# A change to a kernel

A Trainium2 kernel in raw Bass. Each change is traced through the code before it is run; then its result is given, and at the end why.

## The inputs

From the reference program:

~~~python
D_MODEL = 1024
BATCH = 1
SEQ = 256
DEPTH = 2
HEAD_DIM = 64
N_Q_HEADS = 8
N_KV_HEADS = 2
GQA_GROUP = N_Q_HEADS // N_KV_HEADS
ATTN_WIDTH = N_Q_HEADS * HEAD_DIM
KV_WIDTH = N_KV_HEADS * HEAD_DIM
N_CONV_GROUPS = 8
CONV_WIDTH = N_CONV_GROUPS * HEAD_DIM
MIX_WIDTH = ATTN_WIDTH + CONV_WIDTH
CONV_K = 3
WINDOW = 128
BLOCK = 128
D_FF = 2816
NORM_EPS = 1e-6
Q_END = ATTN_WIDTH
K_END = Q_END + KV_WIDTH
V_END = K_END + KV_WIDTH
CB_END = V_END + CONV_WIDTH
CC_END = CB_END + CONV_WIDTH
CH_END = CC_END + CONV_WIDTH
IN_WIDTH = CH_END
DEPTH_2 = 1
N_META = 16
GRID_W = 64
EPS = 1e-6
MLA_HEADS = 8
MLA_NOPE = 128
MLA_ROPE = 64
MLA_V = 128
MLA_Q_RANK = 256
MLA_KV_RANK = 256
MLA_WIDTH = MLA_HEADS * MLA_V
ROPE_BASE = 10000.0
Q_BLOCK = 128
NA_HEADS = 16
NA_HEAD_DIM = 64
NA_WIDTH = NA_HEADS * NA_HEAD_DIM
NA_WIN_R = 8
NA_WIN_C = 16
D_INNER = MLA_WIDTH + NA_WIDTH
IN_SIZES = (MLA_Q_RANK, MLA_KV_RANK, MLA_ROPE, MLA_WIDTH, NA_WIDTH, NA_WIDTH, NA_WIDTH, NA_WIDTH)
def setup_inputs(seed=0):
    out = dict(first_inputs(seed))
    for name, value in second_inputs(seed + 1).items():
        if name != "x":
            out[name + "_2"] = value
    return out
def setup_inputs(seed=0):
    import zlib
    import numpy as np
    out = dict(_drawn_inputs(seed))
    spreads = {}
    factors = {'attn_sink': 4.513,
     'norm_w_2': 6.012,
     'q_lat_norm_w_2': 8.0,
     'kv_lat_norm_w_2': 8.0,
     'mla_qn_w_2': 8.0,
     'mla_qpe_w_2': 8.0,
     'mla_kn_w_2': 8.0,
     'mla_kpe_w_2': 8.0,
     'na_q_norm_w_2': 8.0,
     'na_k_norm_w_2': 8.0,
     'na_meta_bias_2': 3.65}
    for name, (base, spread) in spreads.items():
        noise = np.random.default_rng([zlib.crc32(name.encode()), seed]).standard_normal(out[name].shape)
        drawn = base * np.exp(spread * noise) if base else spread * noise
        out[name] = jnp.asarray(drawn.astype(out[name].dtype))
    for name, factor in factors.items():
        out[name] = (out[name] * factor).astype(out[name].dtype)
    return out
~~~

## The kernel

This version passes the check below. Parts that the changes do not touch are left out, as marked.

~~~python
from contextlib import ExitStack
import numpy as np
import concourse.bass as bass
from concourse import mybir
F32 = mybir.dt.float32
F32R = mybir.dt.float32r
ACT = mybir.ActivationFunctionType
ALU = mybir.AluOpType
AX_X = mybir.AxisListType.X
P = 128
D = 1024
KT = D // P
T = 256
META = 16
TM = T + META
LAYERS = 2
FF = 2816
FT = FF // P
EPS = 1e-6
MASKED = -1e30
HEADS, HD, BLK = 8, 64, 128
QT = HEADS * HD // P
CT = 4
MH, MN, MR = 8, 128, 64
NH = 16
GW, WR, WC = 64, 4, 16
QC, KC = 32, 40
HS = TM + 48
KW = KC * WR
# ... lines 30 to 33 left out
SLOTS = 4
# ... lines 35 to 46 left out
        self.pieces, self.start, self.before, self.w8, self.cols = pieces, start, before, w8, cols
# ... lines 48 to 51 left out
def plan_layer():
    phases, before, w8 = {}, [0] * SLOTS, 0
    for name, pieces, start, cols in (
        ("gu1", GU, 0, PT8), ("dn1", DN, 0, PTD), ("qkv", QKV, 0, PT8), ("conv", CONV, 0, PT8),
        ("wout", WOUT, CONV % SLOTS, PT8), ("gu2", GU, 0, PT8), ("dn2", DN, 0, PTD),
    ):
        phases[name] = Phase(pieces, start, list(before), w8, cols)
        before = [b + u for b, u in zip(before, slot_uses(pieces, start))]
        if cols == PT8:
# ... lines 61 to 86 left out
CONV_ORDER = [(0, 0), (0, 1), (0, 2), (1, 0), (1, 1), (1, 2), (2, 0), (2, 1), (3, 0), (3, 1), (2, 2), (3, 2)]
MIX_ORDER = [0, QT, 1, QT + 1, 2, 3, QT + 2, QT + 3]
# ... lines 89 to 94 left out
TOKENS = {"kv": TM, "kpe": TM, "ql": T, "kn": TM, "qn": T, "qpe": T, "naq": T, "nak": TM, "gate": T}
# ... lines 96 to 101 left out
def build(nc, xT, metaT, w8, wd, small, mats, btab, rope, colmask, metabias, relbias, out):
    with ExitStack() as ctx:
        def sem(name):
            return ctx.enter_context(nc.semaphore(name))
        def sb(name, shape, dt=F32, stack=ctx):
            return stack.enter_context(nc.sbuf_tensor(name, shape, dt))
# ... lines 108 to 122 left out
        pr_all = sb("probs", [P, 4 * TM])
        PT = sb("probs_T", [P, 4, 3 * BLK])
        S, Pr = (a[:, 0:6 * BLK].rearrange("p (s c) -> p s c", s=2) for a in (s_all, pr_all))
        S4, Pr4 = (a[:].rearrange("p (s c) -> p s c", s=4) for a in (s_all, pr_all))
        Sn = s_all[:, 0:4 * NW].rearrange("p (s c) -> p s c", s=4)
        Prn = pr_all[:, 0:8 * BLK].rearrange("p (s c) -> p s c", s=4)
# ... lines 129 to 135 left out
        nm = sb("neg_max", [P, 2 * NH])
# ... lines 137 to 139 left out
        rec = sb("reciprocals", [P, 2 * NH])
        vmask = sb("meta_rows", [P, 1])
        fin = sb("final_gains", [P, 2 * KT])
        ident, ones64, rot = mat[:, 0, :], mat[:, 1, :], mat[:, 2, :]
        with ExitStack() as first:
            sb("g_hi_phase", [P, 48], F32, first)
            ghi = sb("g_hi", [P, FT, T], F32R, first)
            glo = sb("g_lo", [P, FT, T], F32R, first)
            bt = sb("btab_sb", [P, HEADS, 3 * BLK], F32, first)
            q32 = sb("q_32", [P, QT, T], F32, first)
            k32 = sb("k_32", [P, T], F32, first)
            v32 = sb("v_32", [P, 2, P], F32, first)
            cc32 = sb("conv_c", [P, T], F32, first)
            u = sb("conv_u", [P, T + 2], F32, first)
            ya = sb("conv_ya", [P, 2, T], F32, first)
            yb = sb("conv_yb", [P, T], F32, first)
# ... lines 156 to 161 stand in the diff
            ylo = sb("y_lo", [P, 16 * T], F32R, second)
            k_all = sb("k_heads", [P, 8 * NK], F32, second)
            kn = k_all[:, 0:8 * TM].rearrange("p (h c) -> p h c", h=8)
            kna = k_all[:].rearrange("p (h c) -> p h c", h=8)
            qn = sb("q_heads", [P, 8, T], F32, second)
            qp = sb("q_rope", [P, MH // 2, T], F32, second)
            V = sb("v_heads", [P, 3, D], F32, second)
# ... lines 169 to 179 left out
        KEYS = (0, BLK, TM - BLK)
        latw = {"kv": (0, TM, HS), "ql": (QL0, T, T)}
        bank = [ctx.enter_context(nc.psum_tensor(f"bank{i}", [P, 512], F32)) for i in range(8)]
        SCORE, SCORES, TRANS, OUT, SUM, XSUM = 4, (4, 5), (6, 7), 1, 7, 6
# ... lines 184 to 186 left out
        w_used = [sem(f"w_used{s}") for s in range(SLOTS)]
# ... lines 188 to 209 left out
        sc_done, nm_done, sink_set = sem("sc_done"), sem("nm_done"), sem("sink_set")
        exp_done, den_done, rec_done = sem("exp_done"), sem("den_done"), sem("rec_done")
        tr_done, pt_done, pv_done = sem("tr_done"), sem("pt_done"), sem("pv_done")
        pn_done = sem("pn_done")
# ... lines 214 to 239 left out
        STEPS0 = LAYERS * QT
        NA0 = U0 + 2 * MH
        PAIRS = NH // 2
        def wait_output(eng, outs, n):
            piece = outs[n][2]
            if ends_piece(outs, n):
                eng.wait_ge(w_used[piece % SLOTS], uses2(piece))
# ... lines 247 to 250 left out
        def conv_bank(jj, kind):
            return bank[2 if (jj, kind) == (CT - 2, 2) else (2, 3, 0)[kind]][:, 0:T]
        def score_bank(step, hh, mla):
            at = step % 2 * NW
            return bank[2 * (step % 2) + hh][:, 0:TM] if mla else bank[hh][:, at:at + NW]
        def key_window(b):
            return slice(0, NW) if b == 0 else slice(NK - NW, NK)
        def probs_window(v):
            at = 0 if v % 4 < 2 else NK - NW - EDGE
            return Prn[:, v % 4, at:at + NW]
# ... lines 261 to 266 stand in the diff
        def _(sp):
            for s in raw_full:
                sp.sem_inc(s, 16 * PRIME)
            def load_x(p):
                half = slice(p * KT // 2, (p + 1) * KT // 2)
                sp.dma_start(x[:, half, 0:T], xT[:, half]).then_inc(x_loaded[p], 16)
            def load(src, cols, slot, count):
                sp.wait_ge(lo_ready[slot], count - 1)
                sp.dma_start(raw[:, slot, 0:cols], src).then_inc(raw_full[slot], 16)
            def load_phase(name, l, ffn=None):
                ph = PHASES[name]
                def piece(i, j):
                    src = w8[l * W8_LAYER + (ph.w8 + i) + j * SLOTS] if ffn is None else \
                        wd[l * (2 * DN) + (ffn * DN + i) + j * SLOTS]
                    load(src, ph.cols, ph.slot(i), uses(name, i, l, j))
                if name == "conv":
                    for i, (jj, kind) in enumerate(CONV_ORDER):
                        load(w8[l * W8_LAYER + (ph.w8 + 3 * jj + kind)], ph.cols, ph.slot(i), uses(name, i, l))
                    return
                first = l == 0 and name == "gu1"
                if first:
# ... lines 288 to 292 left out
                with sp.Fori(int(first), ph.pieces // SLOTS) as j:
# ... lines 294 to 330 left out
        def _(pool):
# ... lines 332 to 343 left out
            def add_squares(q, weighted=False):
                for k in range(KT - 1):
                    pool.wait_ge(sq_done[k % 2], q * 4 + k // 2 + 1)
                    if weighted:
# ... lines 348 to 350 left out
                        pool.tensor_scalar(dst, sq[:, k % 2, 0:T], w6[:, k:k + 1], None, ALU.mult).then_inc(wsq_step, 1)
# ... lines 352 to 360 left out
            def final_gains():
                pool.tensor_tensor(g67, sml[:, 6 * KT:7 * KT], sml[:, 7 * KT:8 * KT], ALU.mult)
                pool.tensor_tensor(w6, sml[:, 6 * KT:7 * KT], sml[:, 6 * KT:7 * KT], ALU.mult).then_inc(fin_set, 1)
# ... lines 364 to 366 left out
            def meta_squares():
                pool.wait_ge(c_loaded, C_LOADS)
                pool.tensor_tensor(msq, xm, xm, ALU.mult).then_inc(msq_step, 1)
# ... lines 370 to 390 left out
            for l in range(LAYERS):
# ... lines 392 to 394 left out
                for jj in range(CT):
# ... lines 396 to 401 left out
                    for n, at in enumerate((yj, yb[:], yc[:])):
                        pool.tensor_scalar(at, u[:, 2 - n:T + 2 - n], tap[2 - n], None, ALU.mult).then_inc(y_step, 1)
# ... lines 404 to 408 left out
                    pool.tensor_tensor(yj, yj, rs[:, 0, 0:T], ALU.mult).then_inc(y_step, 1)
# ... lines 410 to 420 left out
            for step in range(NH):
# ... lines 422 to 430 left out
                for hh in range(2):
                    mask = cmask[:, b].unsqueeze(2).broadcast_to([P, KC, WR])
                    ins = pool.tensor_tensor(rel[:, s0 + hh, at:at + KW].rearrange("p (k r) -> p k r", r=WR),
                                             grid[:, hh, k0:k0 + KC], mask, ALU.add)
                    ins.then_inc(rel_ready, 1)
        @block.scalar
        def _(act):
# ... lines 438 to 440 left out
            def split(slot, cols, count, at=0):
                act.wait_ge(raw_full[slot], count * 16)
                act.wait_ge(w_used[slot], count - 1)
                act.activation(whi[:, slot, at:at + cols], raw[:, slot, 0:cols], ACT.Copy).then_inc(hi_ready[slot], 1)
            def split_ahead(name, nxt, l, i, j=0, last=True):
                ph, t = PHASES[name], i + LEAD
                if last and t >= ph.pieces:
                    n, t = PHASES[nxt], t - ph.pieces
                    split(n.slot(t), n.cols, uses(nxt, t, l + 1 if nxt == "gu1" else l), tile_at(nxt, t))
                else:
                    split(ph.slot(t), ph.cols, uses(name, t, l, j))
            def square(p, src):
                act.activation(sq[:, p, 0:src.shape[-1]], src, ACT.Square).then_inc(sq_done[p], 1)
            def rstd(total, slot, width, n, count):
                act.activation(lnv[:, slot, 0:n], total, ACT.Ln, scale=1.0 / width, bias=EPS).then_inc(ln_done, 1)
                act.wait_ge(ln_done, count)
                act.activation(rs[:, slot, 0:n], lnv[:, slot, 0:n], ACT.Exp, scale=-0.5).then_inc(rstd_done, 1)
            def final_norm():
# ... lines 459 to 461 left out
                act.activation(lnv[:, 0, 0:T], bank[SUM][:, 0:T], ACT.Ln, scale=1.0 / D, bias=EPS * EPS)\
                   .then_inc(ln_done, 1)
                act.wait_ge(ln_done, 7)
                act.activation(rs[:, 0, 0:T], lnv[:, 0, 0:T], ACT.Exp, scale=-0.5).then_inc(rstd_done, 1)
# ... lines 466 to 468 left out
                act.activation(lnv[:, 0, 0:T], bank[XSUM][:, 0:T], ACT.Ln, scale=1.0 / D, bias=EPS)\
                   .then_inc(ln_done, 1)
                act.wait_ge(ln_done, 8)
                act.activation(rs6, lnv[:, 0, 0:T], ACT.Exp, scale=-0.5).then_inc(rstd_done, 1)
# ... lines 473 to 516 left out
            def qkv(l):
                for i in range(LEAD):
                    split_ahead("qkv", "conv", l, i)
                for i in range(QKV - LEAD, QKV):
                    split_ahead("qkv", "conv", l, i)
            def exp_first(l, p):
# ... lines 523 to 531 stand in the diff
                       .then_inc(exp_done, 1)
            def pt_first(l, p):
                for hh in range(2):
                    u = 2 * p + hh
                    act.wait_ge(tr_done, l * HEADS + u + 1)
                    act.activation(PT[:, u % 4], bank[TRANS[hh]][:, 0:3 * BLK], ACT.Copy).then_inc(pt_done, 1)
# ... lines 538 to 540 left out
            def mix_high(l, jj):
                act.wait_ge(m_done, l * CT + jj + (1 + PRIME))
                act.activation(ghi[:, 4 + jj, :], m32[:, jj % 2], ACT.Copy).then_inc(mix_hi, 1)
            def conv(l):
                for i in range(CONV):
                    q, odd = divmod(i, 2)
                    if i == 2:
                        act.wait_ge(vt_done, l + 1)
                        act.activation(lnv[:, 0, T:TM], bank[OUT][:, T:TM], ACT.Ln, scale=1.0 / D, bias=EPS)\
                           .then_inc(ms_ln, 1)
                        act.activation(v32[:].rearrange("p t c -> p (t c)"), bank[OUT][:, 0:T], ACT.Copy)\
                           .then_inc(v_done, 1)
                        act.wait_ge(ms_ln, l + 1)
# ... lines 554 to 564 stand in the diff
                mix_high(l, CT - 1)
            def wout(l, q):
                for o in range(KT):
                    if o < KT - 1:
                        split_ahead("wout", "gu2", l, o)
# ... lines 570 to 582 left out
            def high_half(slot, half):
# ... lines 584 to 586 left out
                ins = act.activation(whi[:, slot, to + at:to + at + PT8 // 2], raw[:, slot, at:at + PT8 // 2], ACT.Copy)
                ins.then_inc(half_hi if half == 0 else hi_ready[slot], 1)
# ... lines 589 to 678 left out
            def mla_attention():
                for i in range(MH + 3):
# ... lines 681 to 685 left out
                    if 1 <= i <= MH:
                        for hh in range(2):
                            v = unit(0, i - 1, hh)
                            act.wait_ge(tr_done, U0 + v + 1)
                            act.activation(PT[:, v % 4], bank[4 + hh][:, 0:3 * BLK], ACT.Copy).then_inc(pt_done, 1)
# ... lines 691 to 694 left out
            def pair_gate(m):
                if m < 8:
                    act.wait_ge(w_used[(FILL0 + m) % SLOTS], uses2(FILL0 + m))
# ... lines 698 to 726 left out
        def _(dve):
            for s in (*lo_ready, *gate_scaled, *up_scaled, *g_mul, *x_ready, cc_done, u_done, m_done):
                dve.sem_inc(s, PRIME)
            def split(slot, cols, count, at=0):
                dve.wait_ge(hi_ready[slot], count)
                dve.tensor_tensor(wlo[:, slot, at:at + cols], raw[:, slot, 0:cols],
                                  whi[:, slot, at:at + cols].bitcast(F32), ALU.subtract).then_inc(lo_ready[slot], 1)
# ... lines 734 to 748 left out
            def final_norm():
# ... lines 750 to 753 left out
                for k in range(KT + 1):
                    if k < KT:
                        dve.scalar_tensor_tensor(out=h32[:, k % 4, 0:T], in0=x[:, k, 0:T], scalar=g67[:, k:k + 1],
                                                 in1=rs[:, 0, 0:T], op0=ALU.mult, op1=ALU.mult).then_inc(h32_done, 1)
                    if k > 0:
                        low(7, k - 1, (k - 1) % 4)
            def final_x(k):
                if k == 0:
                    dve.wait_ge(rstd_done, 8)
                dve.scalar_tensor_tensor(out=x[:, k, 0:T], in0=x[:, k, 0:T], scalar=sml[:, 6 * KT + k:6 * KT + k + 1],
                                         in1=rs6, op0=ALU.mult, op1=ALU.mult).then_inc(fx_done, 1)
            def gate_up(name, nxt, l, w, q, ahead):
                n11 = l * (2 * HALF) + w * HALF
                def lap(j, last, done=0):
                    for r in range(SLOTS):
# ... lines 769 to 771 left out
                        dve.wait_ge(w_used[r], uses(name, i, l, j))
                        if r % 2 == 0:
                            if p == 0:
                                dve.wait_ge(rstd_done, q + 1)
                            dve.tensor_tensor(sq[:, p, 0:T], bank[2 * p][:, 0:T], rs[:, 0, 0:T], ALU.mult)\
# ... lines 777 to 779 left out
                        else:
                            dve.tensor_tensor(g32[:, p], bank[2 * p + 1][:, 0:T], rs[:, 0, 0:T], ALU.mult)\
# ... lines 782 to 784 left out
                            dve.tensor_tensor(g32[:, p], g32[:, p], sg[:, p], ALU.mult).then_inc(g_mul[p], 1)
# ... lines 786 to 796 left out
            def down(name, nxt, l, q):
                def lap(j, last):
                    for r in range(SLOTS):
                        i = r if not last else DN - SLOTS + r
                        split_ahead(name, nxt, l, i, j, last)
                        if r % 2:
                            p, o2 = r // 2, j if not last else KT // 2 - 1
                            dve.wait_ge(w_used[r], uses(name, i, l, j))
                            xo = x[:, o2 * 2 + p, 0:T]
                            dve.scalar_tensor_tensor(out=xo, in0=bank[4 + p][:, 0:T], scalar=0.5, in1=xo,
                                                     op0=ALU.mult, op1=ALU.add).then_inc(x_ready[p], 1)
# ... lines 808 to 813 left out
            def qkv(l):
                rstd = rs[:, 0, 0:T]
                dst = [q32[:, j, :] for j in range(QT)] + [k32[:], m32[:, 0, :]]
                dve.wait_ge(rstd_done, l * 3 + 2)
                for i in range(QKV):
                    dve.wait_ge(w_used[PHASES["qkv"].slot(i)], uses("qkv", i, l))
                    if i == QT:
                        dve.scalar_tensor_tensor(out=dst[i], in0=bank[i % 4][:, 0:T], scalar=HD ** -0.5, in1=rstd,
                                                 op0=ALU.mult, op1=ALU.mult).then_inc(qkv_done, 1)
                    else:
                        dve.tensor_tensor(dst[i], bank[i % 4][:, 0:T], rstd, ALU.mult).then_inc(qkv_done, 1)
# ... lines 825 to 831 left out
                dve.tensor_tensor(rs[:, 1, 0:T], rstd, rstd, ALU.mult).then_inc(rs2_done, 1)
            def negate_sinks(l, p):
                for hh in range(2):
                    at = G_SINK + p // QT * HEADS + hh * QT + p % QT
                    ins = dve.tensor_scalar(neg_sink[:, p % QT, hh:hh + 1], sml[:, bass.ds(l * HEADS + at, 1)], -1.0, None,
                                            ALU.mult)
                ins.then_inc(sink_set, 1)
            def neg_max_first(l, p):
                dve.wait_ge(sink_set, l * QT + p + 1)
                dve.wait_ge(sc_done, l * HEADS + 2 * p + 2)
                negate_sinks(l, p + 1)
                for hh in range(2):
                    u, h = 2 * p + hh, hh * QT + p
                    for b, cols in enumerate((slice(0, BLK), slice(BLK, 3 * BLK))):
                        ins = dve.tensor_tensor_reduce(S[:, hh, cols], bank[SCORES[hh]][:, cols], bt[:, h, cols],
                                                       -1.0, neg_sink[:, p, hh:hh + 1], ALU.add, ALU.min,
                                                       nm[:, 2 * u + b:2 * u + b + 1])
                    ins.then_inc(nm_done, 1)
            def normalise_first(l, p):
                c = 4 * p
                dve.wait_ge(exp_done, l * HEADS + 2 * p + 2)
                dve.tensor_tensor(den[:, c:c + 4], sums[:, c:c + 4], es[:, c:c + 4], ALU.add).then_inc(den_done, 1)
                dve.wait_ge(den_done, l * QT + p + 1)
                dve.reciprocal(rec[:, c:c + 4], den[:, c:c + 4]).then_inc(rec_done, 1)
                dve.wait_ge(rec_done, l * QT + p + 1)
# ... lines 857 to 863 stand in the diff
                dve.wait_ge(mix_hi, l * 8 + n + 1)
                dve.tensor_tensor(glo[:, k, :], src, ghi[:, k, :].bitcast(F32), ALU.subtract).then_inc(mix_lo, 1)
            def gated(l, jj):
                i = CONV_ORDER.index((jj, 2))
                dve.wait_ge(w_used[PHASES["conv"].slot(i)], uses("conv", i, l))
                dve.wait_ge(y_step, (l * CT + jj) * 6 + (6 + PRIME))
                dve.tensor_tensor(m32[:, jj % 2], conv_bank(jj, 2), ya[:, jj % 2], ALU.mult).then_inc(m_done, 1)
            def conv(l):
                dve.wait_ge(b_loaded, 16)
                dve.wait_ge(const_set, 2)
                for i in range(CONV):
                    jj, kind = CONV_ORDER[i]
                    c = l * CT + jj
                    slot, count = PHASES["conv"].slot(i), uses("conv", i, l)
                    q, odd = divmod(i, 2)
                    if not odd and q < QT:
                        neg_max_first(l, q)
                    if not odd and 2 <= q < QT + 2:
                        mix_low(l, MIX_ORDER.index(q - 2), bank[OUT][:, 0:T])
                    if odd or q >= QT:
# ... lines 884 to 886 left out
                    if kind == 0:
                        dve.wait_ge(w_used[slot], count)
                        dve.wait_ge(rs2_done, l + 1)
                        dve.wait_ge(u_done, c + PRIME)
                        dve.tensor_tensor(cc32[:], bank[2][:, 0:T], rs[:, 1, 0:T], ALU.mult).then_inc(cc_done, 1)
                    if kind == 1:
                        dve.wait_ge(w_used[slot], count)
                        dve.wait_ge(cc_done, c + (1 + PRIME))
                        dve.wait_ge(y_step, c * 6 + (PRIME if jj == 0 else PRIME - 3))
                        dve.tensor_tensor(u[:, 2:T + 2], bank[3][:, 0:T], cc32[:], ALU.mult).then_inc(u_done, 1)
                    if not odd and q < QT:
                        normalise_first(l, q)
                    if i >= 2 and CONV_ORDER[i - 2][1] == 2:
                        jm = CONV_ORDER[i - 2][0]
                        mix_low(l, MIX_ORDER.index(QT + jm), m32[:, jm % 2])
                    if not odd and q < QT:
                        split_ahead("conv", "wout", l, i)
                mix_low(l, MIX_ORDER.index(QT + CT - 2), m32[:, (CT - 2) % 2])
                gated(l, CT - 1)
                mix_low(l, MIX_ORDER.index(QT + CT - 1), m32[:, (CT - 1) % 2])
            def wout(l, q):
                for o in range(KT):
                    dve.wait_ge(w_used[PHASES["wout"].slot(o)], uses("wout", o, l))
# ... lines 910 to 919 left out
            for hh in range(2):
                at = G_SINK + hh * QT
                ins = dve.tensor_scalar(neg_sink[:, 0, hh:hh + 1], sml[:, at:at + 1], -1.0, None, ALU.mult)
            ins.then_inc(sink_set, 1)
            def first_low(k):
                h = slice(k * HS, k * HS + T)
                dve.wait_ge(h_hi, k + 1)
                dve.scalar_tensor_tensor(out=hlo[:, h], in0=x[:, k, 0:T], scalar=sml[:, k:k + 1],
                                         in1=hhi[:, h].bitcast(F32), op0=ALU.mult, op1=ALU.subtract).then_inc(h_lo, 1)
            def low_half(slot, half):
# ... lines 930 to 935 left out
                ins = dve.tensor_tensor(wlo[:, slot, w], raw[:, slot, at:at + PT8 // 2], whi[:, slot, w].bitcast(F32),
                                        ALU.subtract)
                ins.then_inc(half_lo if half == 0 else lo_ready[slot], 1)
# ... lines 939 to 971 left out
            dve.reduce_sum(vmask[:], ident[:, P - META:P], AX_X).then_inc(second_set, 1)
# ... lines 973 to 983 left out
            def silu(count, j, gate, taken):
                dve.wait_ge(th_done, count + 1)
                dve.scalar_tensor_tensor(out=sgate[:, j], in0=sg[:, count % 2], scalar=1.0, in1=gate,
                                         op0=ALU.add, op1=ALU.mult).then_inc(taken, 1)
            def y_product(y, o):
# ... lines 989 to 994 left out
                dve.scalar_tensor_tensor(out=dst, in0=o, scalar=0.5, in1=gate,
                                         op0=ALU.mult, op1=ALU.mult).then_inc(y_done, 1)
# ... lines 997 to 1000 left out
            def projections(outs, st):
                for n in range(len(outs) + LAG + 3):
# ... lines 1003 to 1005 left out
                    if i in st["ropes"]:
# ... lines 1007 to 1015 left out
                        dve.tensor_tensor(dst, Pr[:, 0, 0:nt], Pr[:, 1, 0:nt], ALU.add).then_inc(rope_done, 1)
# ... lines 1017 to 1029 left out
                    if g is not None:
                        dve.wait_ge(rstd_done, 8 + g + 1)
                        for i in st["groups"][g]:
# ... lines 1033 to 1052 left out
                            for dst, src, rstd in parts:
                                ins = dve.scalar_tensor_tensor(
                                    out=dst, in0=src, scalar=sml[:, gain:gain + 1],
                                    in1=rstd, op0=ALU.mult, op1=ALU.mult)
                            ins.then_inc(pj_taken, 1)
# ... lines 1058 to 1082 left out
            def normalise(v, probs):
                c = v % 32
                dve.wait_ge(exp_done, U0 + v + 2)
                dve.reciprocal(rec[:, c:c + 2], sums[:, c:c + 2]).then_inc(rec_done, 1)
                dve.wait_ge(rec_done, STEPS0 + v // 2 + 1)
                for hh in range(2):
                    pr = probs(v + hh)
                    dve.tensor_scalar(pr, pr, rec[:, c + hh:c + hh + 1], None, ALU.mult).then_inc(pn_done, 1)
# ... lines 1091 to 1112 left out
            def pair_neg_max(p):
                for t in range(2):
                    for hh in range(2):
# ... lines 1116 to 1120 left out
                        dve.tensor_tensor_reduce(Sn[:, i % 4], score_bank(t, hh, False), rel[:, i % 4], -1.0, 3.0e38,
                                                 ALU.add, ALU.min, nm[:, c:c + 1]).then_inc(nm_done, 1)
            def taken(m):
# ... lines 1124 to 1126 left out
                else:
                    dve.wait_ge(w_used[piece % SLOTS], uses2(piece))
# ... lines 1129 to 1154 left out
            for o in range(8):
                piece = FILL0 + FILL + o
                split2(piece + LEAD)
                dve.wait_ge(w_used[piece % SLOTS], uses2(piece))
# ... lines 1159 to 1162 left out
        def _(pe):
            for s in w_used:
                pe.sem_inc(s, PRIME)
            def product(o, slot, t, xh, xl, first, last, n=P, at=0):
                h, lo = (w[:, slot, at + t * P:at + (t + 1) * P] for w in (whi, wlo))
                pe.matmul(o, h, xh, start=first, stop=False)
                pe.matmul(o, h, xl, start=False, stop=False)
                return pe.matmul(o, lo, xh, start=False, stop=last)
            def hcols(k, n=T):
                return hhi[:, k * HS:k * HS + n], hlo[:, k * HS:k * HS + n]
            def tile8(o, slot, n=T, at=0):
                for k in range(KT):
                    mm = product(o, slot, k, *hcols(k, n), k == 0, k == KT - 1, at=at)
                mm.then_inc(w_used[slot], 1)
            def first_pair(name, ready, q):
                for k in (*range(KT - 1), KT - 1):
                    for o in (1, 0) if k == KT - 1 else (0,):
# ... lines 1180 to 1182 left out
                        mm = product(bank[o][:, 0:T], o, k, *hcols(k), k == 0, k == KT - 1, at=tile_at(name, o))
                        if k == KT - 1:
                            mm.then_inc(w_used[o], 1)
                    if k == KT - 2:
                        ready(1)
                        sum_norm(q)
                        for k1 in range(KT - 1):
                            product(bank[1][:, 0:T], 1, k1, *hcols(k1), k1 == 0, False, at=tile_at(name, 1))
# ... lines 1191 to 1208 left out
            def sum_squares(p, count, first, last, n, total, lhs):
                pe.wait_ge(sq_done[p], count)
                pe.matmul(bank[total][:, 0:n], lhs, sq[:, p, 0:n], start=first, stop=last)\
                  .then_inc(sq_used[p], 1)
            def gate_up(name, l, w, q):
# ... lines 1214 to 1217 left out
                if q == 0:
                    for r in range(2):
                        for k in range(KT):
# ... lines 1221 to 1226 left out
                            mm = product(bank[r][:, 0:T], r, k, *hcols(k), k == 0, k == KT - 1, at=tile_at(name, r))
                        mm.then_inc(w_used[r], 1)
                else:
                    first_pair(name, lambda r: ready(r, 0), q)
                for r in range(2, SLOTS):
# ... lines 1232 to 1234 left out
                    tile8(bank[r][:, 0:T], r, at=tile_at(name, r))
                with pe.Fori(1, GU // SLOTS) as j:
                    for r in range(SLOTS):
                        ready(r, j)
                        tile8(bank[r][:, 0:T], r)
            def down(name, l, w, q):
                n11 = l * (2 * HALF) + w * HALF
                def lap(j):
                    for r in range(SLOTS):
# ... lines 1244 to 1249 left out
                        for k in range(HALF):
                            f = half * HALF + k
                            mm = product(bank[4 + p][:, 0:T], r, k, ghi[:, f, :], glo[:, f, :], f == 0, f == FT - 1)
                        mm.then_inc(w_used[r], 1)
                with pe.Fori(0, DN // SLOTS) as j:
                    lap(j)
            def qkv(l, q):
                first_pair("qkv", lambda i: pe.wait_ge(lo_ready[PHASES["qkv"].slot(i)], uses("qkv", i, l)), q)
                for i in range(2, QKV):
# ... lines 1259 to 1262 left out
                    tile8(bank[i % 4][:, 0:T], slot)
            def scores_first(l, p):
# ... lines 1265 to 1268 left out
                for q, k in ((slice(0, BLK), slice(0, BLK)), (slice(BLK, T), slice(0, T))):
                    for hh in range(2):
                        r = slice(hh * HD, (hh + 1) * HD)
                        mm = pe.matmul(bank[SCORES[hh]][:, q.start:q.start + k.stop], q32[r, p, q], k32[r, k],
                                       start=True, stop=True)
                        if q.start:
                            mm.then_inc(sc_done, 1)
            def transposes_first(l, p):
                for hh in range(2):
                    u = 2 * p + hh
                    pe.wait_ge(pn_done, l * HEADS + u + 1)
# ... lines 1280 to 1286 stand in the diff
                    pe.wait_ge(v_done, l + 1)
                else:
                    pe.wait_ge(mix_lo, l * 8 + MIX_ORDER.index(p - 1) + 1)
                pe.wait_ge(pt_done, l * HEADS + 2 * p + (2 + PRIME))
                for t, q, cols in ((0, slice(0, T), slice(0, T)), (1, slice(BLK, T), slice(T, 3 * BLK))):
                    for hh in range(2):
                        c = slice(hh * HD, (hh + 1) * HD)
                        mm = pe.matmul(bank[OUT][c, q], v32[:, t, c], PT[:, (2 * p + hh) % 4, cols], start=t == 0,
                                       stop=t == 1, skip_group_check=True)
                        if t == 1:
                            mm.then_inc(pv_done, 1)
            def conv(l):
                pe.wait_ge(c_loaded, C_LOADS)
                scores_first(l, 0)
                for i in range(CONV):
                    jj, kind = CONV_ORDER[i]
                    slot = PHASES["conv"].slot(i)
                    pe.wait_ge(lo_ready[slot], uses("conv", i, l))
                    if i == 0:
                        pe.wait_ge(qkv_done, l * QKV + QKV - 1)
                    if (jj, kind) == (CT - 2, 2):
                        pe.wait_ge(cc_done, l * CT + (CT + PRIME))
                    elif (jj, kind) == (CT - 1, 2):
# ... lines 1310 to 1316 stand in the diff
                        pe.matmul(bank[OUT][:, T:TM], ones[:], msq[:, 0], start=True, stop=True)
                        pe.wait_ge(qkv_done, l * QKV + QKV)
                        for t in range(2):
                            tr = pe.transpose(bank[OUT][:, t * P:(t + 1) * P], m32[:, 0, t * P:(t + 1) * P], ident)
                        tr.then_inc(vt_done, 1)
                    if i % 2 and 2 <= q < QT + 2:
# ... lines 1323 to 1330 stand in the diff
                    pe.wait_ge(lo_ready[slot], uses("wout", i, l))
                pe.wait_ge(u_done, (l + 1) * CT + PRIME)
                pe.wait_ge(m_done, l * CT + (CT - 1 + PRIME))
                s0, s1 = PHASES["wout"].slot(0), PHASES["wout"].slot(1)
                for n, k in enumerate(MIX_ORDER):
                    pe.wait_ge(mix_lo, l * 8 + n + 1)
                    a = product(bank[2][:, 0:T], s0, k, ghi[:, k, :], glo[:, k, :], n == 0, n == KT - 1)
                    b = product(bank[3][:, 0:T], s1, k, ghi[:, k, :], glo[:, k, :], n == 0, n == KT - 1)
                a.then_inc(w_used[s0], 1)
                b.then_inc(w_used[s1], 1)
                for o in range(2, KT):
# ... lines 1342 to 1344 left out
                    for k in range(KT):
                        mm = product(bank[2 + o % 2][:, 0:T], slot, k, ghi[:, k, :], glo[:, k, :], k == 0, k == KT - 1)
                    mm.then_inc(w_used[slot], 1)
# ... lines 1348 to 1361 left out
            def turn_values(outs, i):
                j = outs[i][1]
                pe.wait_ge(nav_copied, j + 1)
                for n, at in enumerate((0, EDGE, EDGE + P)):
                    tr = pe.transpose(bank[out_bank(outs, i)][:, n * P:(n + 1) * P], PT[:, j % 2, at:at + P], ident)
                tr.then_inc(nav_turned, 1)
            def run(outs, n, st_n0):
# ... lines 1369 to 1371 left out
                if kind == "kv":
                    if k == 0:
# ... lines 1374 to 1379 left out
                        for i in range(KT):
                            pe.wait_ge(h_lo, 7 * KT + i + 1)
                            for a in range(2):
                                mm = product(bank[a][:, 0:TM], a, i, *hcols(i, TM), i == 0, i == KT - 1,
                                             at=tile_at("gu1", a))
                                if i == KT - 1:
                                    mm.then_inc(w_used[a], 1)
                    return
                if kind in ("kpe", "ql", "naq", "nak", "gate"):
                    begin(piece)
                    for i in range(KT):
                        mm = product(o[:, 0:TOKENS[kind]], slot, i, *hcols(i, TOKENS[kind]), i == 0, i == KT - 1,
# ... lines 1392 to 1394 left out
                elif kind in ("kn", "qn", "qpe"):
# ... lines 1396 to 1400 left out
                    for i in range(2):
                        c = src + i * step
                        mm = product(o[:, 0:TOKENS[kind]], slot, 2 * (k % 4) + i, yhi[:, c:c + wid],
                                     ylo[:, c:c + wid], i == 0, i == 1)
                elif kind == "uv":
# ... lines 1406 to 1410 left out
                    for i in range(2):
# ... lines 1412 to 1415 left out
                        mm = pe.matmul(o[:], yhi[:, c:c + P], wl, start=False, stop=i == 1)
                else:
                    f = k % 4
                    def values(kp_, ft):
                        s = (piece - 3 + kp_) % SLOTS
                        b = bank[out_bank(outs, n - f + ft)][:, 0:TM]
                        for i in range(2):
                            at = i * 512 + ft * P
                            wh, wl = whi[:, s, at:at + P], wlo[:, s, at:at + P]
                            xh, xl = hcols(2 * kp_ + i, TM)
                            pe.matmul(b, wh, xh, start=kp_ + i == 0, stop=False)
                            pe.matmul(b, wh, xl, start=False, stop=False)
                            mm = pe.matmul(b, wl, xh, start=False, stop=kp_ == 3 and i == 1)
                        return mm
                    if f == 0:
                        for kp_ in range(3):
                            begin(piece - 3 + kp_)
                            for ft in range(4):
                                if kp_ == 0 and k == 0 and ft == 3:
                                    pe.wait_ge(pj_taken, st_n0 + n - 2)
                                mm = values(kp_, ft)
                            mm.then_inc(w_used[(piece - 3 + kp_) % SLOTS], 1)
# ... lines 1438 to 1440 left out
                    mm = values(3, f)
                mm.then_inc(w_used[slot] if last else pj_done, 1)
# ... lines 1443 to 1483 left out
            def mla_transposes(step):
                for hh in range(2):
# ... lines 1486 to 1489 left out
                    for n, c in enumerate(KEYS):
                        tr = pe.transpose(bank[4 + hh][:, n * BLK:(n + 1) * BLK], Pr4[:, v % 4, c:c + BLK], ident)
                    tr.then_inc(tr_done, 1)
            def mla_values(step):
# ... lines 1494 to 1496 left out
                for hh in range(2):
                    v, h, at = unit(0, step, hh), 2 * p + hh, hh * T + t * P
                    pe.wait_ge(pt_done, U0 + v + (1 + PRIME))
                    for n in range(3):
                        mm = pe.matmul(bank[6 + p % 2][:, at:at + P], V[:, n, h * P:(h + 1) * P],
                                       PT[:, v % 4, n * BLK:(n + 1) * BLK], start=n == 0, stop=n == 2)
                    mm.then_inc(pv_done, 1)
# ... lines 1504 to 1521 left out
            def pair_transposes(p):
                for hh in range(2):
                    pe.wait_ge(pn_done, NA0 + 4 * p + 3 + hh)
                    for t in range(2):
                        for n, c in enumerate((0, P if t else EDGE)):
                            at = (2 * t + n) * BLK
                            tr = pe.transpose(bank[4 + hh][:, at:at + BLK], Prn[:, 2 * t + hh, c:c + BLK], ident)
                    tr.then_inc(tr_done, 1)
            def pair_values(p):
# ... lines 1531 to 1535 left out
                for t in range(2):
                    for n, (tile, rows, _) in enumerate(value_tiles(t)):
                        for hh in range(2):
                            h = 2 * p + hh
                            mm = pe.matmul(bank[2 + p % 2][hh * HD:(hh + 1) * HD, t * P:(t + 1) * P],
# ... lines 1541 to 1544 left out
            def fill(m, ks):
# ... lines 1546 to 1554 left out
                for k in ks:
                    xh, xl = hcols(k) if m < 8 else (yhi[:, k * T:(k + 1) * T], ylo[:, k * T:(k + 1) * T])
                    mm = product(fill_out(m), piece % SLOTS, k, xh, xl, k == 0, k == KT - 1)
                if ks[-1] == KT - 1:
                    mm.then_inc(w_used[piece % SLOTS], 1)
            def last_pair(o, k):
# ... lines 1561 to 1565 left out
                mm = product(bank[o][:, 0:T], slot, k, yhi[:, y], ylo[:, y], k == 0, k == KT - 1)
# ... lines 1567 to 1582 left out
            def y_tiles(o, slot, y0):
                for k in range(KT):
                    y = slice((y0 + k) * T, (y0 + k + 1) * T)
                    mm = product(o, slot, k, yhi[:, y], ylo[:, y], k == 0, k == KT - 1)
# ... lines 1587 to 1607 left out
    before = 0 if outs is MLA else sum(not ends_piece(MLA, i) for i in range(len(MLA)))
# ... lines 1609 to 1612 left out
    for n, (kind, k, piece) in enumerate(outs):
# ... lines 1614 to 1617 left out
        if kind in NORM_WIDTH:
# ... lines 1619 to 1647 left out
def kernel(**inputs):
# ... lines 1649 to 1680 left out
    for n, (kind, _, _) in enumerate(MLA):
# ... lines 1682 to 1687 left out
    def cols(v):
# ... lines 1689 to 1716 left out
    bias = a["na_rel_bias_2"][0].reshape(NH, -1)
    at = [((np.arange(6)[None, :, None] + 5 - half) * RELC + WC - 1 + c[None, None, :] - c[:, None, None])
          for half in range(2)]
# ... lines 1720 to 1735 left out
~~~

## The check

Each version is built for the chip and then run in the instruction-level simulator with its race detector on. The run must end, and the outputs must be finite and agree with the reference within bounds. A version can fail by a data race, a semaphore race, a deadlock, NaN or inf, wrong values, a read of memory that it has not written, or a refusal by the build. The simulator fills memory that was never written with NaN and refuses most reads of bytes that still belong to an earlier tile.

## Change 1, to the kernel above

~~~diff
--- before.py
+++ after.py
@@ -156,6 +156,7 @@
             yc = sb("conv_yc", [P, T], F32, first)
             m32 = sb("mix_32", [P, 2, T], F32, first)
             neg_sink = sb("neg_sink", [P, QT, 2], F32, first)
+            pr_odd = sb("probs_odd", [P, 2, 3 * BLK], F32, first)
         with ExitStack() as second:
             sb("y_hi_phase", [P, 48], F32, second)
             yhi = sb("y_hi", [P, 16 * T], F32R, second)
@@ -261,6 +262,8 @@
         def value_tiles(b):
             return ((0, EDGE, 0), (1, P, EDGE)) if b == 0 else ((1, P, 0), (2, EDGE, P))
         C_LOADS = 16 * 6
+        def first_probs(p):
+            return pr_odd if p % 2 else Pr
         def first_square(k):
             return (s_all, pr_all)[k // 4][:, k % 4 * T:(k % 4 + 1) * T]
         @block.sync
@@ -523,9 +526,9 @@
                 for hh in range(2):
                     u = 2 * p + hh
                     act.wait_ge(nm_done, l * HEADS + u + 1)
-                    act.activation(Pr[:, hh, 0:BLK], S[:, hh, 0:BLK], ACT.Exp, bias=nm[:, 2 * u:2 * u + 1],
+                    act.activation(first_probs(p)[:, hh, 0:BLK], S[:, hh, 0:BLK], ACT.Exp, bias=nm[:, 2 * u:2 * u + 1],
                                    scale=-1.0, accum_out=sums[:, 2 * u:2 * u + 1])
-                    act.activation(Pr[:, hh, BLK:3 * BLK], S[:, hh, BLK:3 * BLK], ACT.Exp,
+                    act.activation(first_probs(p)[:, hh, BLK:3 * BLK], S[:, hh, BLK:3 * BLK], ACT.Exp,
                                    bias=nm[:, 2 * u + 1:2 * u + 2], scale=-1.0, accum_out=sums[:, 2 * u + 1:2 * u + 2])
                     sink = sml[:, bass.ds(l * HEADS + (G_SINK + hh * QT + p), 1)]
                     act.activation(es[:, 2 * u:2 * u + 2], nm[:, 2 * u:2 * u + 2], ACT.Exp, bias=sink)\
@@ -554,11 +557,11 @@
                         act.activation(rs[:, 0, T:TM], lnv[:, 0, T:TM], ACT.Exp, scale=-0.5).then_inc(ms_done, 1)
                     if not odd and 2 <= q < QT + 2:
                         out_high(l, q - 2)
-                    if not odd and 1 <= q < QT + 1:
-                        pt_first(l, q - 1)
                     if not odd and q < QT:
                         exp_first(l, q)
                     split_ahead("conv", "wout", l, i)
+                    if not odd and 1 <= q < QT + 1:
+                        pt_first(l, q - 1)
                     if i >= 2 and CONV_ORDER[i - 2][1] == 2:
                         mix_high(l, CONV_ORDER[i - 2][0])
                 mix_high(l, CT - 2)
@@ -857,7 +860,7 @@
                 for hh in range(2):
                     for b, cols in enumerate((slice(0, BLK), slice(BLK, 3 * BLK))):
                         at = c + 2 * hh + b
-                        ins = dve.tensor_scalar(Pr[:, hh, cols], Pr[:, hh, cols], rec[:, at:at + 1], None, ALU.mult)
+                        ins = dve.tensor_scalar(first_probs(p)[:, hh, cols], first_probs(p)[:, hh, cols], rec[:, at:at + 1], None, ALU.mult)
                     ins.then_inc(pn_done, 1)
             def mix_low(l, n, src):
                 k = MIX_ORDER[n]
@@ -1280,7 +1283,7 @@
                     if p > 0:
                         pe.wait_ge(pt_done, l * HEADS + u - 1 + PRIME)
                     for b in range(3):
-                        tr = pe.transpose(bank[TRANS[hh]][:, b * BLK:(b + 1) * BLK], Pr[:, hh, b * BLK:(b + 1) * BLK], ident)
+                        tr = pe.transpose(bank[TRANS[hh]][:, b * BLK:(b + 1) * BLK], first_probs(p)[:, hh, b * BLK:(b + 1) * BLK], ident)
                     tr.then_inc(tr_done, 1)
             def pv_first(l, p):
                 if p == 0:
@@ -1310,7 +1313,11 @@
                         pe.wait_ge(m_done, l * CT + (CT - 2 + PRIME))
                     else:
                         pe.wait_ge([cc_done, u_done, m_done][kind], l * CT + (jj + PRIME))
-                    tile8(conv_bank(jj, kind), slot)
+                    for k in range(KT):
+                        if k == KT // 2 and i % 2 == 0 and 1 <= i // 2 < QT + 1:
+                            transposes_first(l, i // 2 - 1)
+                        mm = product(conv_bank(jj, kind), slot, k, *hcols(k), k == 0, k == KT - 1)
+                    mm.then_inc(w_used[slot], 1)
                     q = (i + 1) // 2
                     if i == 1:
                         pe.wait_ge(msq_step, 4)
@@ -1323,8 +1330,6 @@
                         pv_first(l, q - 2)
                     if i % 2 and q < QT:
                         scores_first(l, q)
-                    if i % 2 and q < QT + 1:
-                        transposes_first(l, q - 1)
             def wout(l, q):
                 for i in range(2):
                     slot = PHASES["wout"].slot(i)
~~~

### Trace

1. The diff, hunk by hunk.
   - `pr_odd`: a new SBUF tensor [128, 2, 384] F32, 3072 bytes per partition, last in the `first` stack.
   - `first_probs(p)`: returns `pr_odd` for odd p and `Pr` for even p.
   - `exp_first`: both Exp outputs go to `first_probs(p)`.
   - ACT `conv`: `pt_first(l, q - 1)` moves from before `exp_first` to after `split_ahead`. Semaphores `tr_done` and `pt_done`, buffer `PT`.
   - `normalise_first`: scales `first_probs(p)` in place.
   - `transposes_first`: reads `first_probs(p)` into banks 6 and 7.
   - PE `conv`: `tile8` is unrolled, with `transposes_first(l, i // 2 - 1)` at k = 4 of even i. The old call after odd tiles is removed.

2. Does every pair still get its transposes, once? QT = 4. The old call ran at i = 1, 3, 5, 7 for p = 0, 1, 2, 3. The new condition `i % 2 == 0 and 1 <= i // 2 < QT + 1` holds at i = 2, 4, 6, 8 and gives p = 0, 1, 2, 3. `pv_first(l, q - 2)` runs at i = 3, 5, 7, 9 for p = 0 to 3, each one tile after its transposes. The set and order are complete.

3. Is the unrolled tile the same as `tile8`? `product(conv_bank(jj, kind), slot, k, *hcols(k), k == 0, k == KT - 1)` has the defaults n = P and at = 0, as `tile8` had, and the last matmul increments `w_used[slot]`. `mm` is assigned after the transposes within the lap, so the increment stays on the tile's own matmul.

4. Can the transposes damage the open accumulation group? The Trainium skill's PSUM page says that a first matmul clears written-bits over its own 2 KiB bank, in the quadrants written, and that a transpose clears likewise. The host tiles are i = 2 (0,2) in bank 0, i = 4 (1,1) in bank 3, i = 6 (2,0) in bank 2 and i = 8 (3,0) in bank 2. `TRANS` is (6, 7). No bank is shared, so the partial sums survive.

5. Is a probability buffer overwritten while still read? `exp_first(2)` at ACT i = 4 writes `Pr`, last read by the transposes of p = 0. ACT at i = 2 ran `pt_first(0)`, whose `act.wait_ge(tr_done, l * HEADS + u + 1)` covers both hh. `exp_first(3)` at i = 6 writes `pr_odd`; `pt_first(1)` ran at i = 4. In the next layer, p = 0 follows `pt_first(2)` at i = 6 and p = 1 follows `pt_first(3)` at i = 8. The transposes had waited for `pn_done`, so the DVE scaling is ordered too. The one-buffer version needed `pt_first(q - 1)` before `exp_first(q)`; with two buffers the lag of two pairs is enough.

6. Are reads after writes kept? DVE waits `exp_done` to `l * HEADS + 2 * p + 2` before scaling, and PE waits `pn_done` to `l * HEADS + u + 1` before transposing. All three use the same p, hence the same buffer. `pr_odd` is written over columns 0 to 383 for both hh before either reader, so no unwritten byte is read. F32 SBUF operands of these shapes match those of `Pr`.

7. `S` and the score banks: DVE's next `neg_max_first(p + 1)` follows `normalise_first(p)`, which waited for `exp_done`, so `S` is free. `scores_first(p)` at i = 2p - 1 formerly had the transposes of p - 2 before it, at i = 2p - 3; now they stand at i = 2p - 2, still before. Its own waits are partly left out and unchanged.

8. `PT` and banks 6, 7: `pt_first(p)` writes slots (2p + hh) % 4, last read by `pv_first(p - 2)` at PE i = 2p - 1. The transposes of p, at i = 2p + 2, come later on PE, and the tensor engine page states that matmuls complete in program order; `tr_done` then orders ACT. Rewriting banks 6 and 7 waits `pt_done` for `l * HEADS + u - 1 + PRIME`, the same hh of the previous pair. `pv_first(3)` at i = 9 still waits for all of pair 3's copies before `wout` reuses anything.

9. The old transposes also made the next tile wait for `pn_done`. Did a conv bank rely on that? Each tile has its own wait: i = 3 needs `cc_done` 1 + PRIME, i = 4 `u_done` 1, i = 5 `m_done` 1, i = 6 `cc_done` 2, i = 8 `cc_done` 3, i = 9 `u_done` 3. Tile 10 in bank 2 waits for `cc_done` CT, and tile 11 in bank 0 for `m_done` CT - 2, the last earlier user of bank 0 being (1,2). For i = 2, bank 0 was last read by qkv output 4, which `qkv_done` at `QKV - 1` covers at i = 0. None leaned on the removed block.

10. Deadlock? At ACT i = 2, `exp_first(1)` needs `nm_done` from DVE i = 2, which needs `sc_done` from PE i = 1: no need of `pt_first(0)`. PE tile 2 then waits `pn_done` of p = 0, from DVE i = 0. ACT afterwards meets `tr_done`.
   - Middle: DVE i = 4, kind 1, waits `w_used` of tile 4, which now includes transposes of p = 1: `pn_done` from DVE i = 2, `pt_done` of p = 0 from ACT i = 2. Both are earlier.
   - DVE i = 4 later waits in `mix_low` for `mix_high(0)`, behind `pt_first(1)` on ACT; that needs PE only to mid tile 4, whose operand was split by an earlier DVE lap.
   - DVE i = 6 waits `w_used` of tile 6: `pn_done` of p = 2 from DVE i = 4, `pt_done` of p = 1 from ACT i = 4.
   - Last: DVE i = 8 waits for tile 8: `pn_done` of p = 3 from DVE i = 6, `pt_done` of p = 2 from ACT i = 6, which had passed `exp_first(3)` with scores from PE i = 5.
   - `split_ahead` now before `pt_first` waits for slot t - SLOTS with t = i + LEAD. LEAD is left out, but even tile i itself finishes without `pt_first(i // 2 - 1)`.

   No cycle appears.

11. Do `mix_hi` counts keep their order? `pt_first` increments only `pt_done`; `out_high` still precedes `mix_high` in each lap, so `MIX_ORDER` indices hold.

12. Space and overlay. The printed `first` tensors total 71912 bytes and become 74984. The printed `second` tensors share that range and continue in lines left out, as do most permanent ones, so no total can be formed. `pr_odd`'s last read is the transposes of layer 1, p = 3, before `pv_first`, `mix_lo` and `wout`. A `second` tensor loaded earlier in that tail would clash, but no printed line shows one.

13. Weighing: no fault is found on any printed line. The riskiest new access is `exp_first(p)` writing its buffer ahead of `pt_first(p - 1)`; it is closed by the `tr_done` wait in `pt_first(p - 2)` one even lap earlier. What remains is the unseen overlay and space. The forecast is a pass.

Verdict before the run: it passes the check (chance of passing: 85 in 100).

### Result

The version passed the check. It also gave the right result on a Trainium2 chip.

## Why change 1 passed

A near version failed with a data race:

~~~text
RaceCondition: Single-core race (core 0)
WRITE(probs) without proper synchronization with prior op READ(probs) which is PE instruction #1828, but this WRITE is only synchronized with PE instructions through #1815.
Prior Instruction I-5861 :  PE Matmult wait:S[pn_done]>=1 out=[dt.float32@bank6_set:[[512, 128], [1, 128]]] in=[dt.float32@mats_sb_set:[[384, 128], [1, 128]], dt.float32@probs_set:[[1088, 128], [1, 128]]] start_tensor_calc=True stop_tensor_calc=True is_transpose=True tile_size=(128, 128) tile_position=(0, 0) 
[cut]
~~~

From that version to this one:

~~~diff
--- before.py
+++ after.py
@@ -157,4 +157,5 @@
             m32 = sb("mix_32", [P, 2, T], F32, first)
             neg_sink = sb("neg_sink", [P, QT, 2], F32, first)
+            pr_odd = sb("probs_odd", [P, 2, 3 * BLK], F32, first)
         with ExitStack() as second:
             sb("y_hi_phase", [P, 48], F32, second)
@@ -262,4 +263,6 @@
             return ((0, EDGE, 0), (1, P, EDGE)) if b == 0 else ((1, P, 0), (2, EDGE, P))
         C_LOADS = 16 * 6
+        def first_probs(p):
+            return pr_odd if p % 2 else Pr
         def first_square(k):
             return (s_all, pr_all)[k // 4][:, k % 4 * T:(k % 4 + 1) * T]
@@ -524,7 +527,7 @@
                     u = 2 * p + hh
                     act.wait_ge(nm_done, l * HEADS + u + 1)
-                    act.activation(Pr[:, hh, 0:BLK], S[:, hh, 0:BLK], ACT.Exp, bias=nm[:, 2 * u:2 * u + 1],
+                    act.activation(first_probs(p)[:, hh, 0:BLK], S[:, hh, 0:BLK], ACT.Exp, bias=nm[:, 2 * u:2 * u + 1],
                                    scale=-1.0, accum_out=sums[:, 2 * u:2 * u + 1])
-                    act.activation(Pr[:, hh, BLK:3 * BLK], S[:, hh, BLK:3 * BLK], ACT.Exp,
+                    act.activation(first_probs(p)[:, hh, BLK:3 * BLK], S[:, hh, BLK:3 * BLK], ACT.Exp,
                                    bias=nm[:, 2 * u + 1:2 * u + 2], scale=-1.0, accum_out=sums[:, 2 * u + 1:2 * u + 2])
                     sink = sml[:, bass.ds(l * HEADS + (G_SINK + hh * QT + p), 1)]
@@ -858,5 +861,5 @@
                     for b, cols in enumerate((slice(0, BLK), slice(BLK, 3 * BLK))):
                         at = c + 2 * hh + b
-                        ins = dve.tensor_scalar(Pr[:, hh, cols], Pr[:, hh, cols], rec[:, at:at + 1], None, ALU.mult)
+                        ins = dve.tensor_scalar(first_probs(p)[:, hh, cols], first_probs(p)[:, hh, cols], rec[:, at:at + 1], None, ALU.mult)
                     ins.then_inc(pn_done, 1)
             def mix_low(l, n, src):
@@ -1281,5 +1284,5 @@
                         pe.wait_ge(pt_done, l * HEADS + u - 1 + PRIME)
                     for b in range(3):
-                        tr = pe.transpose(bank[TRANS[hh]][:, b * BLK:(b + 1) * BLK], Pr[:, hh, b * BLK:(b + 1) * BLK], ident)
+                        tr = pe.transpose(bank[TRANS[hh]][:, b * BLK:(b + 1) * BLK], first_probs(p)[:, hh, b * BLK:(b + 1) * BLK], ident)
                     tr.then_inc(tr_done, 1)
             def pv_first(l, p):
~~~

The delicate place is ACT's `conv`: `exp_first(l, q)` now runs before `pt_first(l, q - 1)`. The latter holds `act.wait_ge(tr_done, l * HEADS + u + 1)`, ACT's proof that PE's transposes have finished reading pair q - 1's probabilities.

With one `Pr`, `exp_first(1)` could overwrite pair 0 while PE still transposes it. The near version differs only in lacking `pr_odd` and `first_probs`, and it failed there. The read is a transpose of `probs` into `bank6` after `pn_done>=1`, so pair 0, hh 0. The writer's id is cut; it is likely the Exp of pair 1.

`return pr_odd if p % 2 else Pr` keeps this version right. Pair p now overwrites pair p - 2's buffer. `pt_first(p - 2)` ran on ACT at i = 2p - 2, and `exp_first(p)` runs at i = 2p: the `tr_done` wait stands one even lap earlier. Writer, scaler and reader all choose the buffer by the same p.

In the original kernel one buffer sufficed because `pt_first(l, q - 1)` stood before `exp_first(l, q)`.

The deciding rule is that engines are ordered only through semaphores, so a buffer that one engine reads may be rewritten by another engine only after a wait covering its last reader. The Trainium skill's architecture page states the first half, and the message shows the race detector enforcing the second.

The trace in hindsight. The forecast was right. Step 5 decided it: it named the lost order, which is the fault the near version's run shows, and found the `tr_done` wait two pairs back.

Step 4 has one false attribution: the PSUM page says "that a transpose clears likewise". The page states it of transposes of 1- or 2-byte elements; these are float32, and the near version's message prints `start_tensor_calc=True`. The conclusion stands, since the host tiles use banks 0, 3, 2 and 2, not 6 or 7.

Step 10 left LEAD open and step 12 the space and the overlay with `second`. The pass settles these for the simulator; the separate chip run gave the right result. Recounted, 71912 and 74984 bytes hold.

To carry over. When a wait that also guards a buffer's reuse is moved behind the next write to that buffer, check that the buffer alternates at every writer and reader, and that the wait for the use two steps back still precedes the write on the writing engine.
